# A change to a kernel

A Trainium2 kernel in raw Bass for eight cores. Each change is traced through the code before it is run; then its result is given, and at the end why.

## The inputs

From the reference program:

~~~python
D_MODEL = 1024
BATCH = 16
SEQ = 2048
DEPTH = 1
HEAD_DIM = 64
DIFF_HEADS = 4
DIFF_VDIM = 2 * HEAD_DIM
DIL_HEADS = 8
DIL_CONFIGS = ((128, 1), (512, 4), (2048, 16))
DIFF_WIDTH = DIFF_HEADS * DIFF_VDIM
DIL_WIDTH = DIL_HEADS * HEAD_DIM
MIX_WIDTH = DIFF_WIDTH + DIL_WIDTH
DIFF_QK_COLS = DIFF_HEADS * 2 * HEAD_DIM
IN_COLS = 2 * DIFF_QK_COLS + DIFF_WIDTH + 3 * DIL_WIDTH
D_FF = 2816
ROPE_THETA = 500000.0
ROPE_DIM = HEAD_DIM // 4
BLOCK = 128
EPS = 1e-5
def setup_inputs(seed: int = 0) -> dict:
    key = jax.random.key(seed)
    ks = jax.random.split(key, 20)
    f32 = jnp.float32
    def nrm(k, shape, scale):
        return jax.random.normal(k, shape, f32) * scale
    def gain(k, shape):
        return 1.0 + 0.02 * jax.random.normal(k, shape, f32)
    return {
        "x": jax.random.normal(ks[0], (BATCH, SEQ, D_MODEL), f32),
        "positions": jnp.broadcast_to(jnp.arange(SEQ, dtype=jnp.int32), (BATCH, SEQ)),
        "ffn1_norm": gain(ks[1], (DEPTH, D_MODEL)),
        "ffn1_gate": nrm(ks[2], (DEPTH, D_MODEL, D_FF), D_MODEL ** -0.5),
        "ffn1_up": nrm(ks[3], (DEPTH, D_MODEL, D_FF), D_MODEL ** -0.5),
        "ffn1_down": nrm(ks[4], (DEPTH, D_FF, D_MODEL), D_FF ** -0.5),
        "mix_norm": gain(ks[5], (DEPTH, D_MODEL)),
        "w_in": nrm(ks[6], (DEPTH, D_MODEL, IN_COLS), D_MODEL ** -0.5),
        "lambda_q1": nrm(ks[7], (DEPTH, HEAD_DIM), 0.1),
        "lambda_k1": nrm(ks[8], (DEPTH, HEAD_DIM), 0.1),
        "lambda_q2": nrm(ks[9], (DEPTH, HEAD_DIM), 0.1),
        "lambda_k2": nrm(ks[10], (DEPTH, HEAD_DIM), 0.1),
        "subln_gain": gain(ks[11], (DEPTH, DIFF_VDIM)),
        "w_out": nrm(ks[12], (DEPTH, MIX_WIDTH, D_MODEL), MIX_WIDTH ** -0.5),
        "ffn2_norm": gain(ks[13], (DEPTH, D_MODEL)),
        "ffn2_gate": nrm(ks[14], (DEPTH, D_MODEL, D_FF), D_MODEL ** -0.5),
        "ffn2_up": nrm(ks[15], (DEPTH, D_MODEL, D_FF), D_MODEL ** -0.5),
        "ffn2_down": nrm(ks[16], (DEPTH, D_FF, D_MODEL), D_FF ** -0.5),
        "final_norm": gain(ks[17], (D_MODEL,)),
    }
~~~

## The kernel

This version passes the check below. Parts that the changes do not touch are left out, as marked.

~~~python
import math
from contextlib import ExitStack
import numpy as np
import ml_dtypes
import concourse.bass as bass
import concourse.mybir as mybir
from concourse.bass_utils import run_bass_kernel_spmd
F32 = mybir.dt.float32
BF16 = mybir.dt.bfloat16
I32 = mybir.dt.int32
ALU = mybir.AluOpType
AF = mybir.ActivationFunctionType
# ... lines 13 to 16 left out
S = 2048
# ... lines 18 to 23 left out
GROUP_OF = [g for g, grp in enumerate(GROUPS) for _ in grp]
NHEAD = 3
FFN_ORDER = [(c, tq) for tq in range(4) for c in range(NHEAD)] + [(c, tq) for c in range(NHEAD, NCH) for tq in range(4)]
FFN_POS = {ct: i for i, ct in enumerate(FFN_ORDER)}
# ... lines 28 to 39 left out
NU = 8
PRE = 20
class Step:
    def __init__(self, u, kind, qt, m):
        self.u, self.kind, self.qt, self.m = u, kind, qt, m
        if kind == "A":
            self.jj = max(0, m - 4 * qt)
            self.width = 512 - 128 * self.jj
            self.masked = m >= 4 * qt
        else:
            self.blocks = dil_blocks(kind, qt)
            self.width = 128 * len(self.blocks)
            self.masked = True
        self.last = kind == "A" and m == 4 * qt + 3
def dil_blocks(kind, qt):
    if kind == "d1":
        return [(512 * qt + 128 * j, 512 * qt + 128 * j, 1, 4 * qt + j, j) for j in range(4)]
    if kind == "b1":
        return [(512 * qt + 128 * (j - 1), 512 * qt + 128 * j, 1, 4 * qt + j - 1, j) for j in range(4) if 4 * qt + j > 0]
    if kind == "d4":
        return [(512 * qt + r, 512 * qt + r, 4, 4 * qt + r, r) for r in range(4)]
    if kind == "b4":
        return [(512 * (qt - 1) + r, 512 * qt + r, 4, 4 * (qt - 1) + r, r) for r in range(4)]
    return [(4 * qt + r, 4 * qt + r, 16, 4 * qt + r, 4 * qt + r) for r in range(4)]
STEPS = []
UNIT0 = []
for _u in range(NU):
    UNIT0.append(len(STEPS))
    if _u < 4:
        STEPS += [Step(_u, "A", _t, _m) for _t in range(4) for _m in range(4 * _t + 4)]
    else:
        STEPS += [Step(_u, "d16", _g, 0) for _g in range(4)]
        for _t in range(4):
            STEPS += [Step(_u, _k, _t, 0) for _k in (("d1", "b1", "d4", "b4") if _t else ("d1", "b1", "d4"))]
            STEPS[-1].last = True
UNIT0.append(len(STEPS))
NS = len(STEPS)
LAG = 3
def running(flags):
    out = [0]
    for f in flags:
        out.append(out[-1] + int(f))
    return out
# ... lines 83 to 127 stand in the diff
    def din(name, shape, dt=F32):
        return nc.dram_tensor(name, list(shape), dt, kind="ExternalInput").ap()
    x_in = din("x", [NSEQ, S, D])
    pos_in = din("positions", [NSEQ, S], I32)
    g_ffn1 = din("ffn1_norm", [1, D])
    w1g = din("ffn1_gate", [D, DFF])
    w1u = din("ffn1_up", [D, DFF])
    w1d = din("ffn1_down", [DFF, D])
    g_mix = din("mix_norm", [1, D])
# ... lines 137 to 152 left out
    w_in_v = w_in.rearrange("(dc p) f -> p dc f", p=128)
# ... lines 154 to 158 left out
    hT = sb("hT", [128, 8, S], BF16)
# ... lines 160 to 163 left out
    ident = sb("ident", [128, 128], BF16)
# ... lines 165 to 171 left out
    gcol = sb("gcol", [128, 1], F32)
# ... lines 173 to 190 left out
    V1 = U16[:, 8192:12320].rearrange("p (s b c) -> p s b c", s=2, b=16)
    mixT = U16[:, 12320:28704].rearrange("p (s t) -> p s t", s=8)
    am = U16[:, 28704:30752].bitcast(F32).rearrange("p (k j c) -> p k j c", k=2, j=4)
    rb = U16[:, 28704:30752].bitcast(F32).rearrange("p (k t) -> p k t", k=2)
    an = U16[:, 30752:31776].rearrange("p (k j c) -> p k j c", k=2, j=4)
    QK = U16[:, 33824:42016].rearrange("p (s t) -> p s t", s=4)
    CS = U16[:, 42016:44064].rearrange("p (s t) -> p s t", s=2)
    RR = U16[:, 44064:46112].rearrange("p (s t) -> p s t", s=2)
    win = U16[:, 46112:52256].rearrange("p (s c f) -> p s c f", s=6, c=8)
# ... lines 200 to 208 left out
    pall = es.enter_context(nc.psum_tensor("pall", [128, 8, 512], F32))
    pb = [pall[:, i, :] for i in range(8)]
    pt = [[pb[i].bitcast(BF16) for i in two] for two in ((0, 1), (2, 3), (2, 3))]
    pt7 = pb[7].bitcast(BF16)
# ... lines 213 to 222 left out
    d_win = [sem(f"d_win{i}") for i in range(6)]
# ... lines 224 to 231 left out
    pe_u, pe_s, pe_av, pe_o = sem("pe_u"), sem("pe_s"), sem("pe_av"), sem("pe_o")
# ... lines 233 to 236 left out
    act_pj = sem("act_pj")
    dve_init, dve_hb, dve_hT = sem("dve_init"), sem("dve_hb"), sem("dve_hT")
    dve_aT, dve_y, dve_rt, dve_o, dve_os = sem("dve_aT"), sem("dve_y"), sem("dve_rt"), sem("dve_o"), sem("dve_os")
    dve_one, dve_tt, dve_ro, dve_m = sem("dve_one"), sem("dve_tt"), sem("dve_ro"), sem("dve_m")
    dve_rd, dve_t, dve_q, dve_ss, dve_x = sem("dve_rd"), sem("dve_t"), sem("dve_q"), sem("dve_ss"), sem("dve_x")
    pool_an = sem("pool_an")
    def use_count(s, n):
        return s * NUSE + n + 1
    def item_made(s, u, k):
        return use_count(s, USE_ITEM[12 * u + k])
# ... lines 247 to 253 stand in the diff
    def values_done(s, i):
        return s * VALUES[NS] + VALUES[i + 1]
    def of_parity(s, u):
        return s * 4 + u // 2 + 1
    def dil_of_parity(s, u):
        return s * 2 + (u - 4) // 2 + 1
    GATHERS, SCATTERS = 20, 4
    block = es.enter_context(nc.Block())
    def sp_gain(e, tn):
# ... lines 263 to 269 left out
    def sp_gather(e, s, u, qk):
        par = u % 2
        for hf in range(2):
            ts = slice(hf * 1024, (hf + 1) * 1024)
            r0 = 64 * hf + 32 * qk
            e.dma_start(out=RR[r0:r0 + 32, 0, :], in_=QK[48:80, 2 * par + qk, ts]).then_inc(d_ga[par], 16)
            for k in range(4):
                p0 = 48 + 8 * (k ^ 1)
                e.dma_start(out=RR[r0 + 8 * k:r0 + 8 * k + 8, 1, :],
                            in_=QK[p0:p0 + 8, 2 * par + qk, ts]).then_inc(d_ga[par], 16)
    def sp_unit(e, s, u):
# ... lines 281 to 283 left out
        e.wait_ge(act_pj, item_done(s, u, 3))
        sp_gather(e, s, u, 0)
        e.wait_ge(act_pj, item_done(s, u, 7))
        sp_gather(e, s, u, 1)
        e.wait_ge(dve_ro, 6 * (s * NU + u + 1))
        for hf in range(2):
            for qk in range(2):
                r0 = 64 * hf + 32 * qk
                e.dma_start(out=QK[48:80, 2 * par + qk, hf * 1024:(hf + 1) * 1024],
                            in_=RR[r0:r0 + 32, 0, :]).then_inc(d_sc[par], 16)
        if u >= 4:
            e.wait_ge(act_pj, item_done(s, u, 11))
            e.dma_start(out=v_dram[par].rearrange("(b i) c -> i b c", i=128), in_=V1[:, par, :, 0:128]).then_inc(d_vs[par], 16)
# ... lines 297 to 300 left out
            if u >= 6:
                e.wait_ge(pe_av, values_done(s, UNIT0[u - 1] - 1))
# ... lines 303 to 307 left out
    def _(e):
        sp_x(e, 0, 0)
        e.dma_start(out=ident[:], in_=c_ident).then_inc(d_ident, 16)
# ... lines 311 to 315 left out
        for i, lap in enumerate((lq1, lk1, lq2, lk2)):
            e.dma_start(out=lamt[:, i, :], in_=lap.partition_broadcast(128)).then_inc(d_lam, 16)
        e.dma_start(out=gcol[:], in_=subln.rearrange("o e -> e o")).then_inc(d_lam, 16)
# ... lines 319 to 321 left out
        for s in range(NSEQ):
# ... lines 323 to 332 left out
            for u in range(NU):
                sp_unit(e, s, u)
            e.wait_ge(pe_u, item_made(s, NU - 1, 11))
            sp_gain(e, 3 * s + 2)
            e.wait_ge(dve_ro, 6 * NU * (s + 1))
            e.dma_start(out=gain_f, in_=g_fin.partition_broadcast(128)).then_inc(d_gain_f, 16)
            for b in range(12, 16):
                e.wait_ge(pe_av, values_done(s, UNIT0[7 if b < 14 else 8] - 1))
# ... lines 341 to 354 left out
    def pool_gate_up(e, f, c):
        wg_v, wu_v = (w.rearrange("(dc p) f -> p dc f", p=128) for w in ffn_w[f % 2][0:2])
        cs = slice(c * 128, (c + 1) * 128)
        held = ring_before(f, c, 3)
        if held:
            e.wait_ge(pe_gate, held[0] * NIT + FFN_POS[held[1], 3] + 1)
        e.dma_start(out=wg_r[:, c % 3], in_=wg_v[:, :, cs]).then_inc(d_wg[c % 3], 16)
        if held:
            e.wait_ge(pe_up, held[0] * NIT + FFN_POS[held[1], 3] + 1)
        e.dma_start(out=wu_r[:, c % 3], in_=wu_v[:, :, cs]).then_inc(d_wu[c % 3], 16)
    def pool_down(e, f, c):
        held = ring_before(f, c, 6)
        if held:
            e.wait_ge(pe_down, (held[0] * NG + GROUP_OF[held[1]] + 1) * 32)
        e.dma_start(out=wd_r[:, c % 6], in_=ffn_w[f % 2][2][c * 128:(c + 1) * 128, :]).then_inc(d_wd[c % 6], 16)
    def pool_ffn_head(e, f):
        if f % 2:
            e.wait_ge(pe_av, VALUES[NS] * (f // 2 + 1))
# ... lines 373 to 382 left out
    def pool_win(e, s, u):
        cols = (128 * u, 512 + 128 * u, 1024 + 128 * u) if u < 4 else tuple(1536 + 512 * k + 128 * (u - 4) for k in range(3))
        for k, col in enumerate(cols):
            n = 3 * u + k
            if u >= 2:
                e.wait_ge(pe_u, item_made(s, u - 2, 4 * k + 3))
            e.dma_start(out=win[:, n % 6], in_=w_in_v[:, :, col:col + 128]).then_inc(d_win[n % 6], 16)
    def pool_scale(e, s, t):
        tg, k = 16 * s + t, t % 2
        e.wait_ge(act_r4, tg + 1)
        if t >= 2:
            e.wait_ge(pe_u, use_count(s, USE_TURN[t - 2]))
        e.tensor_tensor(out=an[:, k], in0=am[:, k], in1=rs4[:, k, :].unsqueeze(2).to_broadcast([128, 4, 128]),
                        op=ALU.mult).then_inc(pool_an, 1)
    def pool_mixer(e, s):
        for u in range(NU):
            if u + 2 < NU:
# ... lines 400 to 403 left out
        e.wait_ge(pe_u, item_made(s, NU - 1, 11))
        for j in range(4, 8):
            e.dma_start(out=wout[1][:, j - 4, :], in_=w_out[j * 128:(j + 1) * 128, :]).then_inc(d_wout, 16)
        e.wait_ge(pe_s, s * NS + UNIT0[NU - 1])
# ... lines 408 to 410 left out
    def _(e):
# ... lines 412 to 421 left out
    def pe_turn(e, tn, t):
# ... lines 423 to 428 left out
        else:
            if tn % 3 == 2:
                e.wait_ge(act_e, NS * (tn // 3 + 1))
            elif tn % 3 == 1:
                e.wait_ge(dve_aT, (2 * (tn // 3) + 1) * NIT)
            elif tn > 0:
                e.wait_ge(act_silu, 2 * (tn // 3) * NIT)
        for dc in range(8):
            ins = e.transpose(pt[tn % 3][k][:, dc * 128:(dc + 1) * 128], hb[:, k, dc * 128:(dc + 1) * 128], ident[:])
        ins.then_inc(pe_tr, 1)
# ... lines 439 to 443 left out
    def pe_gate_up(e, f, c, tq):
        it = f * NIT + FFN_POS[c, tq]
        k = it % 2
        ts = slice(tq * 512, (tq + 1) * 512)
# ... lines 448 to 450 left out
        for dc in range(8):
            ins = e.matmul(pb[k], lhsT=wg_r[:, c % 3, dc, :], rhs=hT[:, dc, ts], start=dc == 0, stop=dc == 7)
        ins.then_inc(pe_gate, 1)
# ... lines 454 to 456 left out
        for dc in range(8):
            ins = e.matmul(pb[2 + k], lhsT=wu_r[:, c % 3, dc, :], rhs=hT[:, dc, ts], start=dc == 0, stop=dc == 7)
        ins.then_inc(pe_up, 1)
    def pe_y_block(e, f, g, b):
# ... lines 461 to 466 left out
        for dh in range(2):
# ... lines 468 to 470 left out
            for cc in grp:
                ins = e.matmul(pb[4 + yi % 4], lhsT=aT[:, cc % 8, b * 128:(b + 1) * 128],
                               rhs=wd_r[:, cc % 6, dh * 512:(dh + 1) * 512], start=cc == grp[0], stop=cc == grp[-1])
            ins.then_inc(pe_down, 1)
    def pe_ffn_head(e, f, tn, turned):
        for tq in range(4):
            for t in range(max(turned, 4 * tq), 4 * tq + 4):
                if t == 4 * tq and tq > 0:
                    e.wait_ge(act_silu, f * NIT + FFN_POS[NHEAD - 1, tq - 1] + 1)
                pe_turn(e, tn, t)
            pe_hT_block(e, tn, 4 * tq + 3)
            if turned == NT and tq == 0:
                pe_hT_block(e, tn, NT - 1)
                if f % 2 == 1:
                    e.wait_ge(dve_o, 32 * (f // 2 + 1))
            for c in range(NHEAD):
                pe_gate_up(e, f, c, tq)
    def pe_ffn_body(e, f):
        for c in range(NHEAD, NCH):
            for tq in range(4):
                pe_gate_up(e, f, c, tq)
            g = GROUP_OF[c]
# ... lines 493 to 529 stand in the diff
        g = s * NS + i
        par, kp = st.u % 2, g % 2
        Qt, Kt = QK[:, 2 * par, :], QK[:, 2 * par + 1, :]
        if i == UNIT0[st.u]:
            e.wait_ge(act_pj, item_done(s, st.u, 7))
            e.wait_ge(d_sc[par], 16 * SCATTERS * of_parity(s, st.u))
        if i >= 2:
            e.wait_ge(act_e, g - 1)
        if st.kind == "A":
            q0 = st.qt * 512 + 128 * st.jj
            for c in range(2):
                ps = slice(64 * c, 64 * c + 64)
                ins = e.matmul(pb[2 * kp + c][:, 0:st.width], lhsT=Kt[ps, st.m * 128:(st.m + 1) * 128],
                               rhs=Qt[ps, q0:(st.qt + 1) * 512], start=True, stop=True)
        else:
            for n, (k0, q0, d, v, o) in enumerate(st.blocks):
                for h in range(2):
                    ps = slice(64 * h, 64 * h + 64)
                    ins = e.matmul(pb[2 * kp + h][:, 128 * n:128 * n + 128], lhsT=Kt[ps, k0:k0 + 127 * d + 1:d],
                                   rhs=Qt[ps, q0:q0 + 127 * d + 1:d], start=True, stop=True)
        ins.then_inc(pe_s, 1)
    def pe_values_diff(e, s, i):
        st = STEPS[i]
        par, slot = st.u % 2, (s * NS + i) % 4
        t = 4 * st.u + st.qt
        e.wait_ge(act_e, s * NS + i + 1)
        if i == UNIT0[st.u]:
            e.wait_ge(act_pj, item_done(s, st.u, 11))
        if st.masked:
            e.wait_ge(dve_m, s * MASKS[NS] + MASKS[i + 1])
        for j in range(st.jj, 4):
            for c in range(2):
                n = 2 * j + c
                if st.m == 0 and n % 3 == 0:
                    if t == 0:
                        wait_taken(e, s, PRE - 1)
                    else:
                        e.wait_ge(dve_q, 4 * (16 * s + t - 1) + 2 + n // 3)
                ins = e.matmul(pb[4 + n // 3][:, n % 3 * 129:n % 3 * 129 + 129],
                               lhsT=PT[:, slot, c, (j - st.jj) * 128:(j - st.jj + 1) * 128], rhs=V1[:, par, st.m, :],
                               start=st.m == 0 and n % 3 == 0, stop=False, skip_group_check=True)
        ins.then_inc(pe_av, 1)
    def pe_values_dil(e, s, i):
        st = STEPS[i]
        par, slot = st.u % 2, (s * NS + i) % 4
        t = 4 * (st.u - 4) + st.qt
        X, Y = pb[4 + 2 * (t % 2)], pb[5]
        e.wait_ge(dve_m, s * MASKS[NS] + MASKS[i + 1])
        if st.kind == "d1":
            if t >= 2:
                e.wait_ge(dve_x, 16 * s + t - 1)
            else:
                e.wait_ge(dve_q, 64 * (s + 1))
            if t >= 1:
                e.wait_ge(act_y, 16 * s + t)
            if st.qt == 0:
                e.wait_ge(act_pj, item_done(s, st.u, 11))
                e.wait_ge(d_vl[par], 32 * dil_of_parity(s, st.u))
        V = V1 if st.kind in ("d1", "b1") else V4
        n0 = st.blocks[0][4]
        for n, (k0, q0, d, v, o) in enumerate(st.blocks):
            cols = slice(128 * o, 128 * o + 128) if d == 1 else slice(o, 512, 4)
            for h in range(2):
                hs = slice(64 * h, 64 * h + 64)
                e.matmul(X[hs, cols], lhsT=V[:, par, v, hs], rhs=PT[:, slot, h, 128 * n:128 * n + 128],
                         start=st.kind == "d1" and n == 0, stop=False, skip_group_check=True)
        for h in range(2):
            hs = slice(64 * h, 64 * h + 64)
            if st.kind in ("d1", "b1"):
                out, rhs = Y[hs, 128 * n0:512], PT[:, slot, h, 0:st.width]
            else:
                out, rhs = Y[hs, :].rearrange("p (i r) -> p r i", r=4), PT[:, slot, h, :].rearrange("p (r i) -> p r i", r=4)
            ins = e.matmul(out, lhsT=onesb[:], rhs=rhs, start=st.kind == "d1", stop=False, skip_group_check=True)
        if st.kind == "d1":
            q = slice(32 * st.qt, 32 * st.qt + 32)
            for r in range(16):
                for h in range(2):
                    hs = slice(64 * h, 64 * h + 64)
                    e.matmul(X[hs, r:512:16], lhsT=V16[:, par, r, hs], rhs=PT16[:, h, 128 * r + q.start:128 * r + q.stop],
                             start=False, stop=False, skip_group_check=True)
            for h in range(2):
                hs = slice(64 * h, 64 * h + 64)
                ins = e.matmul(Y[hs, :].rearrange("p (i r) -> p r i", r=16), lhsT=onesb[:],
# ... lines 613 to 634 stand in the diff
            e.wait_ge(dve_tt, 16 * (s + 1))
            wait_taken(e, s, NUSE - 1)
            e.wait_ge(dve_x, 16 * (s + 1))
        for dh in range(2):
            yi = s * 32 + b * 2 + dh
            if b >= 2:
                e.wait_ge(dve_o, yi - 3)
            for j in range(8):
                ins = e.matmul(pb[4 + yi % 4], lhsT=mixT[:, j, b * 128:(b + 1) * 128],
                               rhs=wout[j // 4][:, j % 4, dh * 512:(dh + 1) * 512], start=j == 0, stop=j == 7)
            ins.then_inc(pe_o, 1)
    @block.tensor
    def _(e):
# ... lines 648 to 669 left out
    def act_square(e, tn, t):
        seq, w = divmod(tn, 3)
        i = tn * 16 + t
        src = x_sb[:, t, :]
        if w == 0 and seq == 0:
            e.wait_ge(d_x[t], 16)
        elif w == 0:
            src = xst[:, t % 3, :]
            e.wait_ge(d_xt[t % 3], 16 * ((seq - 1) * len(range(t % 3, NT, 3)) + t // 3 + 1))
        elif w == 1:
# ... lines 680 to 688 left out
        e.activation(out=junk[:], in_=src, func=AF.Square, accum_out=ss[:, 0, t:t + 1]).then_inc(act_sq, 1)
# ... lines 690 to 701 left out
    def act_turn(e, tn, t):
        e.wait_ge(pe_tr, tn * 16 + t + 1)
        e.copy(out=hT[:, :, t * 128:(t + 1) * 128], in_=pt[tn % 3][t % 2].rearrange("p (c t) -> p c t", c=8)).then_inc(act_hT, 1)
# ... lines 705 to 731 left out
    def act_ffn(e, f):
        for c, tq in FFN_ORDER:
            it = f * NIT + FFN_POS[c, tq]
# ... lines 735 to 738 left out
            e.activation(out=sg[:, k, :], in_=pb[k], func=AF.Silu).then_inc(act_silu, 1)
            if f == 0 and c == 0 and tq < 3:
                for t in range(4 * tq + 4, 4 * tq + 8):
                    act_square(e, 0, t)
                act_root(e, 0, 4 * tq + 4, 4)
            if f % 2 == 0 and f > 0 and FFN_POS[c, tq] < 12:
                q, r = divmod(FFN_POS[c, tq], 3)
# ... lines 746 to 750 left out
            if f % 2 == 0 and 6 <= c < 8 and tq == 2:
                act_sin_tile(e, f // 2, c - 6, 0)
            if f % 2 == 0 and 7 <= c < 9 and tq == 0:
                act_sin_tile(e, f // 2, c - 7, 1)
    def act_exp(e, s, i):
        st = STEPS[i]
        g = s * NS + i
        kp = g % 2
        e.wait_ge(pe_s, g + 1)
        if st.kind == "d16":
            out = PT16[:, :, 512 * st.qt:512 * (st.qt + 1)]
            if st.u > 4:
                e.wait_ge(pe_av, values_done(s, UNIT0[st.u] - 4))
        else:
            out = PT[:, g % 4, :, 0:st.width]
            if i >= 4:
                e.wait_ge(pe_av, values_done(s, i - 4))
        e.activation(out=out, in_=pall[:, 2 * kp:2 * kp + 2, 0:st.width], func=AF.Exp, scale=0.125).then_inc(act_e, 1)
    def act_rms(e, s, t):
        tg, k = 16 * s + t, t % 2
        e.wait_ge(dve_ss, 4 * (tg + 1))
        if tg >= 2:
            e.wait_ge(pool_an, tg - 1)
        e.activation(out=rs4[:, k, :], in_=ss4[:, k, :], func=AF.Ln, bias=epsc[:], scale=1.0 / 128).then_inc(act_l4, 1)
        e.wait_ge(act_l4, tg + 1)
        e.activation(out=rs4[:, k, :], in_=rs4[:, k, :], func=AF.Exp, scale=-0.5).then_inc(act_r4, 1)
    def act_den(e, s, i):
        t = 4 * (STEPS[i].u - 4) + STEPS[i].qt
        e.wait_ge(pe_av, values_done(s, i))
        if t >= 2:
            e.wait_ge(dve_x, 16 * s + t - 1)
        else:
            e.wait_ge(pool_an, 16 * (s + 1))
        e.activation(out=rb[:, t % 2, :], in_=pb[5], func=AF.Ln).then_inc(act_y, 1)
    def act_rec(e, s, i):
# ... lines 786 to 815 stand in the diff
        for t in range(4):
            act_stat(e, 0, t)
        e.wait_ge(dve_init, 3)
        e.activation(out=lams[:, 2:4], in_=lams[:, 0:2], func=AF.Exp).then_inc(act_lam, 1)
        for s in range(NSEQ):
            act_ffn(e, 2 * s)
            for b in range(NT + 2):
                if b < NT:
                    act_stat(e, 3 * s + 1, b)
# ... lines 825 to 843 left out
    def dve_norm_block(e, tn, t):
# ... lines 845 to 850 left out
        src = xst[:, t % 3, :] if tn % 3 == 0 and tn > 0 else x_sb[:, t, :]
        e.scalar_tensor_tensor(out=hb[:, k, :], in0=src, scalar=rstd[:, 0, t:t + 1],
                               in1=gain_b if tn % 3 == 2 else gain_a,
                               op0=ALU.mult, op1=ALU.mult).then_inc(dve_hb, 1)
    def dve_turn(e, tn, t):
        e.wait_ge(pe_tr, tn * 16 + t + 1)
        e.tensor_copy(out=hT[:, :, t * 128:(t + 1) * 128],
                      in_=pt[tn % 3][t % 2].rearrange("p (c t) -> p c t", c=8)).then_inc(dve_hT, 1)
    def dve_y_block(e, f, g, b):
        for dh in range(2):
# ... lines 861 to 867 left out
            e.scalar_tensor_tensor(out=xs, in0=pb[4 + yi % 4], scalar=0.5, in1=xs, op0=ALU.mult, op1=ALU.add).then_inc(dve_y, 1)
    def dve_gate(e, f, c, tq):
        it = f * NIT + FFN_POS[c, tq]
# ... lines 871 to 873 left out
        if c >= 8:
            e.wait_ge(pe_down, (f * NG + GROUP_OF[c - 8]) * 32 + 8 * (tq + 1))
        e.tensor_tensor(out=aT[:, c % 8, tq * 512:(tq + 1) * 512], in0=sg[:, k, :], in1=pb[2 + k], op=ALU.mult).then_inc(dve_aT, 1)
    def dve_final(e, s, t):
# ... lines 878 to 882 left out
        e.scalar_tensor_tensor(out=ostage[:, t % 4, :], in0=x_sb[:, t, :], scalar=rstd[:, 1, t:t + 1], in1=gain_f,
                               op0=ALU.mult, op1=ALU.mult).then_inc(dve_os, 1)
    def dve_final_part(e, f, it):
        q, r = divmod(it - 3, 3)
# ... lines 887 to 889 left out
    def dve_ffn_head(e, f, tn, turned):
        for tq in range(4):
            for t in range(max(turned, 4 * tq), 4 * tq + 5):
                if t < min(NT, 4 * tq + 4):
                    dve_norm_block(e, tn, t)
                if t > max(turned, 4 * tq):
                    dve_turn(e, tn, t - 1)
            if f == 0 and tq == 0:
                dve_lambda(e)
            for c in range(NHEAD):
                dve_gate(e, f, c, tq)
                dve_final_part(e, f, FFN_POS[c, tq])
    def dve_ffn_body(e, f):
        for c in range(NHEAD, NCH):
            for tq in range(4):
                dve_gate(e, f, c, tq)
                dve_final_part(e, f, FFN_POS[c, tq])
                if f % 2 == 0 and 6 <= c < 8:
                    dve_table(e, f // 2, c - 6, tq)
# ... lines 909 to 912 left out
    def dve_table(e, s, ch, part):
# ... lines 914 to 916 left out
        if part == 0:
# ... lines 918 to 922 left out
            e.tensor_scalar(out=ang, in0=posi[:, ch * 512:(ch + 1) * 512], scalar1=invf[:, 0:1], scalar2=None,
                            op0=ALU.mult).then_inc(dve_rt, 1)
            e.wait_ge(dve_rt, n + 1)
            e.tensor_scalar(out=ni, in0=ang, scalar1=1.0 / (2 * PI), scalar2=None, op0=ALU.mult).then_inc(dve_rt, 1)
# ... lines 927 to 929 left out
            e.scalar_tensor_tensor(out=r_, in0=ni, scalar=-2 * PI, in1=ang, op0=ALU.mult, op1=ALU.add).then_inc(dve_rt, 1)
        elif part == 1:
            dve_wrap(e, n + 3)
        elif part == 2:
            e.wait_ge(act_sin, 4 * s + 2 * ch + 1)
            e.wait_ge(dve_rt, n + 6)
            e.tensor_scalar(out=r_, in0=r_, scalar1=PI / 2, scalar2=None, op0=ALU.add).then_inc(dve_rt, 1)
        else:
            dve_wrap(e, n + 7)
    def dve_wrap(e, n):
        r_, m_ = rope_r[:, 0, :], rope_r[:, 1, :]
        e.wait_ge(dve_rt, n)
        e.tensor_scalar(out=m_, in0=r_, scalar1=PIC, scalar2=-2 * PI, op0=ALU.is_gt, op1=ALU.mult).then_inc(dve_rt, 1)
        e.wait_ge(dve_rt, n + 1)
# ... lines 944 to 954 stand in the diff
        e.wait_ge(d_ga[par], 16 * GATHERS * of_parity(s, u))
        if u == 0:
            e.wait_ge(act_sin, 4 * (s + 1))
            e.wait_ge(pe_tr, 16 * (3 * s + 2))
        for ch in range(2):
            cs = slice(512 * ch, 512 * ch + 512)
            if n + 3 * ch > 0:
                e.wait_ge(dve_ro, n + 3 * ch)
            e.tensor_tensor(out=rt[:, 0, :], in0=RR[:, 0, cs], in1=CS[:, 0, cs], op=ALU.mult).then_inc(dve_ro, 1)
            e.tensor_tensor(out=rt[:, 1, :], in0=RR[:, 1, cs], in1=CS[:, 1, cs], op=ALU.mult).then_inc(dve_ro, 1)
            e.wait_ge(dve_ro, n + 3 * ch + 2)
            e.tensor_tensor(out=RR[:, 0, cs], in0=rt[:, 0, :], in1=rt[:, 1, :], op=ALU.add).then_inc(dve_ro, 1)
    def dve_mask(e, s, i):
        st = STEPS[i]
        e.wait_ge(act_e, s * NS + i + 1)
        nb = 1 if st.kind == "A" else len(st.blocks)
        if st.kind == "d16":
            v = PT16[:, :, 512 * st.qt:512 * (st.qt + 1)]
        else:
            v = PT[:, (s * NS + i) % 4, :, 0:128 * nb]
        v = v.rearrange("p h (n q) -> p h n q", q=128)
        mk = maskb[:, 128:256] if st.kind in ("b1", "b4") else maskb[:, 0:128]
        e.tensor_tensor(out=v, in0=v, in1=mk.unsqueeze(1).unsqueeze(1).to_broadcast([128, 2, nb, 128]),
                        op=ALU.mult).then_inc(dve_m, 1)
    def dve_blocks(e, s, i):
        st = STEPS[i]
        if st.kind != "A" or st.m <= 4 * st.qt:
            return
        js = ((0,), (1, 2), (3,))[st.m - 4 * st.qt - 1]
        t = 4 * st.u + st.qt
        tg, k = 16 * s + t, t % 2
        n0 = 4 * tg + js[0]
        def sums(n):
            return 2048 + 512 * (n // 3) + 129 * (n % 3)
        e.wait_ge(pe_av, values_done(s, i))
        if js[0] == 0 and tg >= 2:
            e.wait_ge(pool_an, tg - 1)
            e.wait_ge(act_l4, tg - 1)
        if n0 > 0:
            e.wait_ge(dve_ss, n0)
        for j in js:
            d1, d2 = sums(2 * j) + 128, sums(2 * j + 1) + 128
            e.reciprocal(out=rden[:, k, 2 * j:2 * j + 2], in_=pflat[:, d1:d2 + 1:d2 - d1]).then_inc(dve_rd, 1)
        for j in js:
            o2 = sums(2 * j + 1)
            e.wait_ge(dve_rd, 4 * tg + j + 1)
            e.tensor_scalar(out=tmpj[:, j, :], in0=pflat[:, o2:o2 + 128], scalar1=rden[:, k, 2 * j + 1:2 * j + 2],
                            scalar2=neglam[:, 0:1], op0=ALU.mult, op1=ALU.mult).then_inc(dve_t, 1)
        for j in js:
            o1 = sums(2 * j)
            e.wait_ge(dve_t, 4 * tg + j + 1)
            e.scalar_tensor_tensor(out=am[:, k, j, :], in0=pflat[:, o1:o1 + 128], scalar=rden[:, k, 2 * j:2 * j + 1],
                                   in1=tmpj[:, j, :], op0=ALU.mult, op1=ALU.add).then_inc(dve_q, 1)
        for j in js:
            e.wait_ge(dve_q, 4 * tg + j + 1)
            e.scalar_tensor_tensor(out=tmpj[:, j, :], in0=am[:, k, j, :], scalar=1.0, in1=am[:, k, j, :], op0=ALU.mult,
                                   op1=ALU.mult, accum_out=ss4[:, k, j:j + 1]).then_inc(dve_ss, 1)
    def dve_div(e, s, i):
        st = STEPS[i]
        t = 4 * (st.u - 4) + st.qt
        e.wait_ge(act_r, 16 * s + t + 1)
        e.tensor_tensor(out=mixT[:, st.u, st.qt * 512:(st.qt + 1) * 512], in0=pb[4 + 2 * (t % 2)], in1=rb[:, t % 2, :],
                        op=ALU.mult).then_inc(dve_x, 1)
    def dve_mixer(e, s):
# ... lines 1019 to 1035 stand in the diff
            xs = x_sb[:, b, dh * 512:(dh + 1) * 512]
            e.wait_ge(pe_o, yi + 1)
            if b >= 12:
                e.wait_ge(d_xr[b - 12], 16 * (s + 1))
            e.tensor_tensor(out=xs, in0=pb[4 + yi % 4], in1=xs, op=ALU.add).then_inc(dve_o, 1)
    def dve_lambda(e):
        e.wait_ge(d_lam, 80)
        e.tensor_tensor(out=lamt[:, 0, :], in0=lamt[:, 0, :], in1=lamt[:, 1, :], op=ALU.mult)
        e.tensor_tensor(out=lamt[:, 2, :], in0=lamt[:, 2, :], in1=lamt[:, 3, :], op=ALU.mult)
        e.tensor_scalar(out=gcol[:], in0=gcol[:], scalar1=1.0 - LAMBDA_INIT, scalar2=None, op0=ALU.mult).then_inc(dve_init, 1)
# ... lines 1046 to 1054 left out
    def _(e):
        e.memset(onesb[:], 1.0)
        e.memset(epsc[:], EPS).then_inc(dve_init, 1)
        for s in range(NSEQ):
# ... lines 1059 to 1073 left out
            for b in range(NT):
# ... lines 1075 to 1077 left out
                elif b >= 1:
# ... lines 1079 to 1099 left out
def make_in_maps(inputs):
    consts = make_consts()
    w = {}
    for k, v in inputs.items():
# ... lines 1104 to 1110 left out
        if k == "w_in":
            for c0 in (0, 512, 1536, 2048):
                t = a[:, c0:c0 + 512].reshape(D, 4, 128)
                a = np.concatenate([a[:, :c0], np.concatenate([t[:, :, 16:64], t[:, :, 0:16], t[:, :, 64:]], axis=2).reshape(D, 512),
                                    a[:, c0 + 512:]], axis=1)
# ... lines 1116 to 1119 left out
    for c in range(NCORES):
# ... lines 1121 to 1124 left out
        maps.append(m)
# ... lines 1126 to 1131 left out
~~~

## The check

Each version is built for the chip and then run in the instruction-level simulator with its race detector on. The run must end, and the outputs must be finite and agree with the reference within bounds. A version can fail by a data race, a semaphore race, a deadlock, NaN or inf, wrong values, a read of memory that it has not written, or a refusal by the build. The simulator fills memory that was never written with NaN and refuses most reads of bytes that still belong to an earlier tile.

## Change 1, to the kernel above

~~~diff
--- before.py
+++ after.py
@@ -83,45 +83,74 @@
 MASKS = running(st.masked for st in STEPS)
 VALUES = running(st.kind != "d16" for st in STEPS)
 TILE_OF = running(st.last for st in STEPS)
-def fill_plan():
-    fill = [None] * NS
-    for u in range(NU - 1):
-        b, v0 = UNIT0[u], 12 * (u + 1)
-        if u == 0:
-            plan = zip((3, 7, 15, 27), range(8, 12))
-        elif u < 4:
-            plan = zip((1, 3, 7, 9, 12, 15, 18, 21, 24, 27, 31, 35), range(12))
-        else:
-            plan = zip((0, 1, 2, 3, 4, 5, 6, 7, 9, 10, 11, 12), range(12))
-        for t, k in plan:
-            fill[b + t] = v0 + k
-    return fill
-FILL = fill_plan()
-TURN = [None] * NS
-USE_ITEM, USE_TURN, USES = {}, {}, []
+ROUNDS = [(_i, _i + 1) for _i in range(0, UNIT0[4], 2)] + [(_i,) for _i in range(UNIT0[4], NS)]
+NR = len(ROUNDS)
+DIL0 = UNIT0[4] // 2
+PRODUCTS = [ROUNDS[_r - 1] if 0 < _r < DIL0 else () for _r in range(NR)]
+PRODUCTS[DIL0], PRODUCTS[DIL0 + 1] = (UNIT0[4] - 2,), (UNIT0[4] - 1,)
+for _r in range(DIL0 + LAG, NR):
+    PRODUCTS[_r] = (ROUNDS[_r][0] - LAG,)
+class Use:
+    def __init__(self, kind, which, part=None, side=0):
+        self.kind, self.which, self.part, self.side = kind, which, part, side
+        self.width = 256 if part is not None or kind == "t" else 512
+        self.n = None
+USES = [Use("p", _k) for _k in range(PRE)]
+FILL = [[] for _ in range(NR)]
+RMS = [None] * NR
 def use_plan():
-    for k in range(PRE):
-        USE_ITEM[k] = len(USES)
-        USES.append("p")
     due = []
-    for i in range(NS):
-        if FILL[i] is not None:
-            USE_ITEM[FILL[i]] = len(USES)
-            USES.append("p")
-        elif due and i >= due[0][0]:
-            TURN[i] = due.pop(0)[1]
-            USE_TURN[TURN[i]] = len(USES)
-            USES.append("t")
-        if STEPS[i].kind == "A" and STEPS[i].last:
-            due.append((i + 10, 4 * STEPS[i].u + STEPS[i].qt))
+    side = 0
+    for r, steps in enumerate(ROUNDS):
+        u = STEPS[steps[0]].u
+        if u < 4:
+            local = r - UNIT0[u] // 2
+            if u == 0:
+                count = 1 if local in (1, 4, 5, 7, 9, 11, 13, 15) else 0
+                first = 16 + [1, 4, 5, 7, 9, 11, 13, 15].index(local) if count else 0
+            else:
+                counts = (2, 2, 1, 1, 2, 2, 1, 1, 1, 1, 2, 2, 1, 1, 1, 1, 1, 1, 0, 0)
+                count, first = counts[local], sum(counts[:local])
+            for h in range(first, first + count):
+                FILL[r].append(Use("p", 12 * (u + 1) + h // 2, h % 2, side))
+                side = 1 - side
+        elif u < NU - 1:
+            local = steps[0] - UNIT0[u]
+            order = (0, 1, 2, 3, 4, 5, 6, 7, 9, 10, 11, 12)
+            if local in order:
+                FILL[r].append(Use("p", 12 * (u + 1) + order.index(local)))
+        if due and r >= due[0][0] and not any(w.width == 512 for w in FILL[r]):
+            FILL[r].append(Use("t", due.pop(0)[1], None, side))
+            side = 1 - side
+        st = STEPS[steps[-1]]
+        if st.kind == "A" and st.last:
+            tile = 4 * st.u + st.qt
+            due.append((r + (5 if r + 1 < DIL0 else 9), tile))
+            RMS[r + (3 if r + 1 < DIL0 else 5)] = tile
+        USES.extend(FILL[r])
     assert not due
 use_plan()
 NUSE = len(USES)
-ITEMS = running(w == "p" for w in USES)
-TURNS = running(w == "t" for w in USES)
-ROPE_AT = {UNIT0[0] + 20: 1}
+for _n, _w in enumerate(USES):
+    _w.n = _n
+ITEMS = running(_w.kind == "p" for _w in USES)
+TURNS = running(_w.kind == "t" for _w in USES)
+USE_ITEM = {_w.which: _w.n for _w in USES if _w.kind == "p"}
+USE_TURN = {_w.which: _w.n for _w in USES if _w.kind == "t"}
+def holders():
+    out = []
+    last = {}
+    for w in USES:
+        bank = 4 + w.n % 4 if w.n < PRE else 7
+        sides = (0, 1) if w.width == 512 else (w.side,)
+        out.append(sorted({last[bank, k] for k in sides if (bank, k) in last}))
+        for k in sides:
+            last[bank, k] = w.n
+    return out
+HELD = holders()
+ROPE_AT = {14: 1}
 for _u in range(1, NU - 1):
-    ROPE_AT[UNIT0[_u] + (32 if _u < 4 else 13)] = _u + 1
+    ROPE_AT[UNIT0[_u] // 2 + 16 if _u < 4 else DIL0 + UNIT0[_u] - UNIT0[4] + 12] = _u + 1
 def build_nc():
     nc = bass.Bass("TRN2", target_bir_lowering=False)
     es = ExitStack()
@@ -247,7 +276,7 @@
     def item_done(s, u, k):
         return s * ITEMS[NUSE] + ITEMS[USE_ITEM[12 * u + k] + 1]
     def wait_taken(e, s, n):
-        if USES[n] == "p":
+        if USES[n].kind == "p":
             e.wait_ge(act_pj, s * ITEMS[NUSE] + ITEMS[n + 1])
         else:
             e.wait_ge(dve_tt, s * TURNS[NUSE] + TURNS[n + 1])
@@ -493,37 +522,38 @@
             if c == GROUPS[g][-1] and g < NG - 1:
                 for b in range(NT):
                     pe_y_block(e, f, g, b)
-    def pe_item(e, s, item):
-        u, k = divmod(item, 12)
+    def pe_item(e, s, w):
+        u, k = divmod(w.which, 12)
         kind, idx = divmod(k, 4)
-        use = USE_ITEM[item]
-        w = (3 * u + kind) % 6
-        bank = pb[4 + item % 4] if item < PRE else pb[7]
-        if item == 0:
+        n = (3 * u + kind) % 6
+        bank = pb[4 + w.n % 4] if w.n < PRE else pb[7]
+        if w.n == 0:
             e.wait_ge(dve_y, (2 * s + 1) * NG * 32)
-        if item >= PRE:
-            wait_taken(e, s, use - 1)
-        elif item >= 4:
-            wait_taken(e, s, use - 4)
-        if idx == 0:
-            e.wait_ge(d_win[w], 16 * (s * 4 + (3 * u + kind) // 6 + 1))
+        for held in HELD[w.n]:
+            wait_taken(e, s, held)
+        if idx == 0 and not w.part:
+            e.wait_ge(d_win[n], 16 * (s * 4 + (3 * u + kind) // 6 + 1))
         if u == 0 and kind == 0:
             pe_hT_block(e, 3 * s + 1, 4 * idx + 3)
+        t0 = 512 * idx + 256 * (w.part or 0)
         if kind < 2:
+            out = bank[:, 256 * w.side:256 * w.side + w.width]
             for dc in range(8):
-                ins = e.matmul(bank, lhsT=win[:, w, dc, :], rhs=hT[:, dc, idx * 512:(idx + 1) * 512], start=dc == 0, stop=dc == 7)
-        else:
-            for b in range(4):
-                t0 = idx * 512 + b * 128
+                ins = e.matmul(out, lhsT=win[:, n, dc, :], rhs=hT[:, dc, t0:t0 + w.width], start=dc == 0, stop=dc == 7)
+        else:
+            for b in range(w.width // 128):
+                c0 = 256 * w.side + 128 * b
                 for dc in range(8):
-                    ins = e.matmul(bank[:, b * 128:(b + 1) * 128], lhsT=hT[:, dc, t0:t0 + 128], rhs=win[:, w, dc, :],
+                    ins = e.matmul(bank[:, c0:c0 + 128], lhsT=hT[:, dc, t0 + 128 * b:t0 + 128 * b + 128], rhs=win[:, n, dc, :],
                                    start=dc == 0, stop=dc == 7)
         ins.then_inc(pe_u, 1)
-    def pe_turn_tile(e, s, t):
-        wait_taken(e, s, USE_TURN[t] - 1)
-        e.wait_ge(pool_an, 16 * s + t + 1)
+    def pe_turn_tile(e, s, w):
+        for held in HELD[w.n]:
+            wait_taken(e, s, held)
+        e.wait_ge(pool_an, 16 * s + w.which + 1)
         for j in range(4):
-            ins = e.transpose(pt7[:, j * 128:(j + 1) * 128], an[:, t % 2, j, :], ident[:])
+            c0 = 512 * w.side + 128 * j
+            ins = e.transpose(pt7[:, c0:c0 + 128], an[:, w.which % 2, j, :], ident[:])
         ins.then_inc(pe_u, 1)
     def pe_scores(e, s, i):
         st = STEPS[i]
@@ -613,22 +643,26 @@
                                rhs=PT16[:, h, :].rearrange("p (r i) -> p r i", r=16)[:, :, q],
                                start=False, stop=False, skip_group_check=True)
         ins.then_inc(pe_av, 1)
+    def pe_values(e, s, i):
+        if STEPS[i].kind == "A":
+            pe_values_diff(e, s, i)
+        elif STEPS[i].kind != "d16":
+            pe_values_dil(e, s, i)
     def pe_mixer(e, s):
-        for item in range(PRE):
-            pe_item(e, s, item)
-        for i in range(NS + LAG):
-            if i < NS:
+        for w in USES[:PRE]:
+            pe_item(e, s, w)
+        for r in range(NR):
+            for i in ROUNDS[r]:
                 pe_scores(e, s, i)
-                if FILL[i] is not None:
-                    pe_item(e, s, FILL[i])
-                if TURN[i] is not None:
-                    pe_turn_tile(e, s, TURN[i])
-            if i >= LAG:
-                kind = STEPS[i - LAG].kind
-                if kind == "A":
-                    pe_values_diff(e, s, i - LAG)
-                elif kind != "d16":
-                    pe_values_dil(e, s, i - LAG)
+            for w in FILL[r]:
+                if w.kind == "p":
+                    pe_item(e, s, w)
+                else:
+                    pe_turn_tile(e, s, w)
+            for i in PRODUCTS[r]:
+                pe_values(e, s, i)
+        for i in range(NS - LAG, NS):
+            pe_values(e, s, i)
     def pe_out_block(e, s, b):
         if b == 0:
             e.wait_ge(d_wout, 128 * (s + 1))
@@ -786,30 +820,39 @@
         t = 4 * (STEPS[i].u - 4) + STEPS[i].qt
         e.wait_ge(act_y, 16 * s + t + 1)
         e.activation(out=rb[:, t % 2, :], in_=rb[:, t % 2, :], func=AF.Exp, scale=-1.0).then_inc(act_r, 1)
-    def act_item(e, s, n):
-        u, k = divmod(n, 12)
+    def act_item(e, s, w):
+        u, k = divmod(w.which, 12)
         kind, idx = divmod(k, 4)
-        bank = pb[4 + n % 4] if n < PRE else pb[7]
-        e.wait_ge(pe_u, item_made(s, u, k))
+        bank = pb[4 + w.n % 4] if w.n < PRE else pb[7]
+        src = bank[:, 256 * w.side:256 * w.side + w.width]
+        t0 = 512 * idx + 256 * (w.part or 0)
+        e.wait_ge(pe_u, use_count(s, w.n))
         if kind < 2:
-            e.copy(out=QK[:, 2 * (u % 2) + kind, idx * 512:(idx + 1) * 512], in_=bank).then_inc(act_pj, 1)
-        else:
-            e.copy(out=V1[:, u % 2, 4 * idx:4 * idx + 4, 0:128], in_=bank.rearrange("p (b c) -> p b c", b=4)).then_inc(act_pj, 1)
+            e.copy(out=QK[:, 2 * (u % 2) + kind, t0:t0 + w.width], in_=src).then_inc(act_pj, 1)
+        else:
+            e.copy(out=V1[:, u % 2, t0 // 128:(t0 + w.width) // 128, 0:128],
+                   in_=src.rearrange("p (b c) -> p b c", c=128)).then_inc(act_pj, 1)
     def act_mixer(e, s):
-        for item in range(PRE):
-            act_item(e, s, item)
-        for i in range(NS + LAG + 1):
-            ends = i >= LAG + 1 and STEPS[i - LAG - 1].kind != "A" and STEPS[i - LAG - 1].last
+        for w in USES[:PRE]:
+            act_item(e, s, w)
+        for r in range(NR):
+            i = ROUNDS[r][0] - LAG - 1
+            ends = i >= UNIT0[4] and STEPS[i].last
             if ends:
-                act_den(e, s, i - LAG - 1)
-            if i < NS:
-                act_exp(e, s, i)
+                act_den(e, s, i)
+            for k in ROUNDS[r]:
+                act_exp(e, s, k)
             if ends:
-                act_rec(e, s, i - LAG - 1)
-            if i < NS and FILL[i] is not None:
-                act_item(e, s, FILL[i])
-            if i >= 6 and STEPS[i - 6].kind == "A" and STEPS[i - 6].last:
-                act_rms(e, s, 4 * STEPS[i - 6].u + STEPS[i - 6].qt)
+                act_rec(e, s, i)
+            for w in FILL[r]:
+                if w.kind == "p":
+                    act_item(e, s, w)
+            if RMS[r] is not None:
+                act_rms(e, s, RMS[r])
+        for i in range(NS - LAG - 1, NS):
+            if STEPS[i].last:
+                act_den(e, s, i)
+                act_rec(e, s, i)
     @block.scalar
     def _(e):
         e.wait_ge(dve_init, 1)
@@ -944,11 +987,11 @@
         e.tensor_tensor(out=r_, in0=r_, in1=m_, op=ALU.add).then_inc(dve_rt, 1)
         e.wait_ge(dve_rt, n + 2)
         e.tensor_scalar(out=r_, in0=r_, scalar1=-PIC, scalar2=PIC, op0=ALU.max, op1=ALU.min).then_inc(dve_rt, 1)
-    def dve_turned(e, s, t):
-        h, tq = divmod(t, 4)
-        e.wait_ge(pe_u, use_count(s, USE_TURN[t]))
-        e.tensor_scalar(out=mixT[:, h, tq * 512:(tq + 1) * 512], in0=pt7[:, 0:512], scalar1=gcol[:, 0:1], scalar2=None,
-                        op0=ALU.mult).then_inc(dve_tt, 1)
+    def dve_turned(e, s, w):
+        h, tq = divmod(w.which, 4)
+        e.wait_ge(pe_u, use_count(s, w.n))
+        e.tensor_scalar(out=mixT[:, h, tq * 512:(tq + 1) * 512], in0=pt7[:, 512 * w.side:512 * w.side + 512],
+                        scalar1=gcol[:, 0:1], scalar2=None, op0=ALU.mult).then_inc(dve_tt, 1)
     def dve_rope(e, s, u):
         n = 6 * (s * NU + u)
         par = u % 2
@@ -1019,17 +1062,26 @@
         e.memset(V1[:, :, :, 128:129], 1.0).then_inc(dve_one, 1)
         e.wait_ge(dve_one, s + 1)
         dve_rope(e, s, 0)
-        for i in range(NS + LAG + 2):
-            if 1 <= i <= NS and TURN[i - 1] is not None:
-                dve_turned(e, s, TURN[i - 1])
-            if LAG + 1 <= i < NS + LAG + 1:
-                dve_blocks(e, s, i - LAG - 1)
-            if i >= LAG + 2 and STEPS[i - LAG - 2].kind != "A" and STEPS[i - LAG - 2].last:
-                dve_div(e, s, i - LAG - 2)
-            if 1 <= i <= NS and STEPS[i - 1].masked:
-                dve_mask(e, s, i - 1)
-            if i in ROPE_AT:
-                dve_rope(e, s, ROPE_AT[i])
+        for r in range(NR):
+            if r < DIL0:
+                for i in ROUNDS[r]:
+                    if STEPS[i].masked:
+                        dve_mask(e, s, i)
+            for w in FILL[r]:
+                if w.kind == "t":
+                    dve_turned(e, s, w)
+            for i in PRODUCTS[r]:
+                dve_blocks(e, s, i)
+            if r >= DIL0:
+                i = ROUNDS[r][0]
+                if i - LAG - 1 >= UNIT0[4] and STEPS[i - LAG - 1].last:
+                    dve_div(e, s, i - LAG - 1)
+                dve_mask(e, s, i)
+            if r in ROPE_AT:
+                dve_rope(e, s, ROPE_AT[r])
+        for i in range(NS - LAG - 1, NS):
+            if STEPS[i].last:
+                dve_div(e, s, i)
     def dve_out_block(e, s, b):
         for dh in range(2):
             yi = s * 32 + b * 2 + dh
~~~

### Trace

1. The hunks in order.
 - Plan: steps become ROUNDS (pairs for u<4, singles after) with PRODUCTS, FILL, RMS, HELD and ROPE_AT. Items of units 1 to 3, and the last four of unit 1, split into 256-column halves with a `side`.
 - `wait_taken` reads `USES[n].kind`.
 - `pe_item` and `pe_turn_tile` write half of bank 7 and wait on HELD.
 - `pe_mixer` runs scores, fills, then products per round.
 - `act_item` and `act_mixer` copy half banks to QK and V1, with a tail loop.
 - `dve_turned` reads half of `pt7`.
 - `dve_mixer` runs by rounds, with a tail for `dve_div`.

2. Plan counts. Unit 0's fill has 8 halves, h=16..23, so items 20..23. Items 12..19 are in PRE=20. For u=1..3 the counts sum to 2+2+1+1+2+2+1+1+1+1+2+2+6=24 halves, which is 12 items. Dilated units place 12 whole items. `USE_ITEM` is a dict, so part 1 overwrites part 0, and `item_done` and `item_made` mean the finished item. Each item is filled exactly once.

3. Products. UNIT0[4]=160, DIL0=80, NS=236, NR=156. Round r<80 takes the previous pair. Round 80 takes step 158, round 81 takes 159, round 82 nothing, and round 83 takes step 160. The tail covers NS-3..NS-1. Every step appears once and in order, so `VALUES` counts still match.

4. Is there a cycle in the paired rounds? Scores of step i wait `act_e, g - 1`, the exp two steps back, from the previous round. Exps of round r wait `values_done(s, i - 4)`, products that PE issues in round r-1. Products in round r wait for masks of round r-1, which DVE runs first in that round. `dve_turned` in round r waits for a fill that PE issues before its products of that round. No loop closes here.

5. Turn chain. Tile 0 ends in round 1, its blocks run in round 2, `act_rms` in round 4 and its turn in round 6. Tile 15 ends in round 79: blocks in 81, RMS in 84, turn due at 88. Unit 4's local 8 is missing from `order`, so round 88 has no 512-wide use and the turn fits. `act_den` first runs for step 166, in round 90, and waits `pool_an, 16 * (s + 1)`, already reachable. Middle trip: tile 5's first block, in round 25, needs pool_an of tile 3, whose RMS is in round 22. No deadlock follows.

6. The dilated tail. `act_den` and `dve_div` for step i-4 come in step i's round; its product is issued one round earlier. The in-loop range ends at step NS-5=231, and the tail handles 232..235, of which only 235 is last. The order den, exp, rec on ACT, then div on DVE, lets each wait be met. `ROPE_AT` uses round 14 for unit 1, local 16 for the attention units and local 12 for the dilated ones; the gather needs item 7, filled by local 10 and local 7 respectively. The head of `sp_unit` is left out, so its waits rest unchecked.

7. QK and V1 reuse. Items of u+1 overwrite u-1's parity. ACT copies them only after exps of unit u, hence after u-1's scores. V copies start near local 11 (or 9), after exps that waited for older products. These writes are ordered.

8. Is `start=True` on one half harmful to the other half? The Trainium skill's PSUM page states that the first matmul clears has_written bits over the whole 2 KiB bank but leaves the data. Each half's groups finish on PE before the next begin, and the finished half is only read. Values survive.

9. Operand shapes. The item's moving operand is 256 columns and the output is a 1 KiB fp32 half. The turn writes bf16 columns 512*side to 512*side+512, four 128-column blocks, also 1 KiB. The copy into V1 has 2 blocks of 128. These are legal.

10. Bank 7 between engines. Before, a use with `item >= PRE` waited `wait_taken(e, s, use - 1)`, so PE wrote bank 7 only after the previous reader had finished. Now `out.append(sorted({last[bank, k] for k in sides if (bank, k) in last}))` looks only at the same side. Does some other wait order the other half's reader?

11. By hand. Use 20 (side 0, round 1) holds 19. The next use, 21 (side 1, round 4), also holds only 19. There, distance and score waits order ACT: scores of round 4 wait exps of round 3, queued on ACT after the round 1 copy, and ScalarE is FIFO. Use 20 is therefore covered.

12. Adjacent rounds differ. Rounds 4 and 5 of unit 0 each hold a half. ACT runs round 4's exps, then copies its half from bank 7. PE in round 5 waits only for round 4's exps before its scores, then fills the opposite half. Nothing makes it wait for that copy.

13. Unit 1, local 0 is plainer: count 2. PE issues `pe_item` for use n on one side, increments `pe_u`, and goes straight to use n+1 on the other side. The latter waits for the holder of its own side, an older use. ACT's `e.wait_ge(pe_u, use_count(s, w.n))` releases the copy of use n at the same moment. PE writes columns of bank 7, partitions 0..127, while ScalarE reads its other columns. The `act_pj` of use n is not waited on.

14. Turns do the same with VectorE: `dve_turned` reads one half while a following item may write the other.

15. Disjoint bytes do not help on the chip. The Trainium skill's PSUM page records that a TensorE write and a ScalarE or VectorE access on one bank and quadrant collide even at disjoint columns, with wrong data read. The rest of the kernel keeps to whole banks: step 4qt+2 writes banks 5 and 6 while DVE reads j=0 in bank 4, and the waits on `dve_q` release one bank at a time.

16. Weighing. The round schedule, counts and waits close. The byte ranges of bank 7 are protected by HELD; its bank is not. Back-to-back halves in units 1 to 3 make the overlap near certain on any schedule where ACT is free. The doubt is whether the race detector works by bank or by byte; if by byte, the version would pass. The forecast is a PSUM bank conflict on `pb[7]` between PE's half write and ACT's half read.

Verdict before the run: it fails with a data race (chance of passing: 36 in 100).

### Result

The version failed with a data race.

~~~text
PsumBankConflict: PSUM bank conflict (core 0): PE WRITE(pall) and the earlier Activation READ(pall) both use PSUM bank 7, partitions 0-31, and nothing orders them: the earlier instruction is Activation instruction #219 and engine PE is only synchronized with Activation instructions through #218.
Prior Instruction I-25793 : ACT TensorCopy out=[dt.bfloat16@U16_set+10514:[[52256, 128], [129, 2], [1, 128]]] in=[dt.float32@pall_set+3840:[[4096, 128], [1, 256]]]  update:S[act_pj]++1
Current Instruction I-4880 :  PE Matmult out=[dt.float32@pall_set+3584:[[4096, 128], [1, 128]]] in=[dt.bfloat16@U16_set+51232:[[52256, 128], [1, 128]], dt.bfloat16@hT_set+512:[[16384, 128], [1, 128]]] start_tensor_calc=True stop_tensor_calc=False tile_size=(128, 128) tile_position=(0, 0) 
~~~

## Trying a fix

Step 12 found it: #219 is the ACT copy of use 21 (pall+3840, side 1, round 4); PE's write at pall+3584 is use 22 (side 0, round 5), synchronized only through #218, step 9's exp. `holders` must order bank 7's uses across both sides.

~~~diff
--- before.py
+++ after.py
@@ -143,8 +143,6 @@
     for w in USES:
         bank = 4 + w.n % 4 if w.n < PRE else 7
-        sides = (0, 1) if w.width == 512 else (w.side,)
-        out.append(sorted({last[bank, k] for k in sides if (bank, k) in last}))
-        for k in sides:
-            last[bank, k] = w.n
+        out.append([last[bank]] if bank in last else [])
+        last[bank] = w.n
     return out
 HELD = holders()
~~~

Every use from 20 on now waits until ACT or DVE has taken the preceding use of bank 7, turns included; the first twenty keep their distance of four. The readers need only the current round's scores and older products, all issued by PE before the wait, so no cycle appears. Rounds, halves and counts stay. What remains is a hidden fault, chiefly in the left-out head of `sp_unit` or in a reused buffer. Chance of passing: 85 in 100.

The patched version passed the check.

The pass confirms that holding by bank orders PE behind both readers; the patched version was not run on a chip. It cures the fault and gives up filling one half of bank 7 while the other is read, so `side` now only picks columns. "need only the current round's scores and older products" is false: an earlier `act_rms` also waits on `pool_an`, behind an older turn. No cycle follows.

## Why change 1 failed

The rule is bank × quadrant, whatever the columns; it stands in the message and in the Trainium skill's PSUM page. Before the change, `wait_taken(e, s, use - 1)` for items and `wait_taken(e, s, USE_TURN[t] - 1)` for turns protected the bank. A chip would be harmed when the two accesses overlap: the page reports PSUM_COLLISION and mostly wrong data read. No chip run is shown.

The trace in hindsight. Steps 10 and 12 decided it: same-side holding, then two neighbouring rounds of unit 0. Step 13's unit 1 case has the same hole but comes later.

Step 1, "Items of units 1 to 3": the fills running in units 1 to 3 are items of units 2 to 4.
Step 5, "its blocks run in round 2" and "blocks in 81": only the last blocks do; j=0 of tile 0 runs in round 1, and tile 15's blocks run in rounds 79, 80 and 81.
Step 7, "V copies start near local 11 (or 9)": in unit 0 they start at local 1.
Step 9, "The item's moving operand is 256 columns": true of Q and K halves only; a V half is two 128-column groups with `win` as the moving operand.

The result settles step 16's doubt: the detector goes by bank. Step 14's VectorE case was not run alone; the patched version closes it too, since items and turns share the hold by bank. Step 6 left the head of `sp_unit` open; the patched version passed with it as it stands.

To carry over. When a change splits a PSUM bank into halves with separate owners, check that every TensorE write is still ordered, by its own wait or through others, against the ScalarE and VectorE accesses to any columns of that bank in the 32-partition quadrants it touches, since disjoint columns do not separate them.
